# A change to a kernel

A Trainium2 kernel in raw Bass. Each change is traced through the code before it is run; then its result is given, and at the end why.

## The inputs

From the reference program:

~~~python
D_MODEL = 1024
BATCH = 1
SEQ = 2048
DEPTH = 2
GRID_W = 64
CTX_LEN = 256
N_EVEN = (DEPTH + 1) // 2
N_ODD = DEPTH // 2
EPS = 1e-6
GLA_HEADS = 4
GLA_DK = 64
GLA_DV = 128
GLA_GATE_RANK = 16
GLA_TAU = 16.0
GLA_CHUNK = 64
MLA_HEADS = 4
MLA_Q_RANK = 256
MLA_KV_RANK = 128
MLA_NOPE = 128
MLA_ROPE = 64
MLA_V = 128
ROPE_BASE = 10000.0
Q_BLOCK = 128
FOURIER_GROUPS = 4
FOURIER_GW = D_MODEL // FOURIER_GROUPS
D_FF = 2816
N_EXPERTS = 8
TOP_K = 2
D_FF_EXPERT = 3584
IN_SPLITS = (GLA_HEADS * GLA_DK, GLA_HEADS * GLA_DK, GLA_HEADS * GLA_DV, GLA_GATE_RANK, GLA_GATE_RANK,
             GLA_HEADS * GLA_DV, MLA_Q_RANK, MLA_KV_RANK, MLA_ROPE)
D_IN = (2 * GLA_HEADS * GLA_DK + 2 * GLA_HEADS * GLA_DV + 2 * GLA_GATE_RANK
        + MLA_Q_RANK + MLA_KV_RANK + MLA_ROPE)
MIX_WIDTH = GLA_HEADS * GLA_DV + MLA_HEADS * MLA_V
kernel_name = "hybrid_gla_mla_fnet_moe_dit"
~~~

The reference program's inputs, by name, type and shape:

~~~text
x: float32 [1, 2048, 1024]
c: float32 [1, 1024]
ctx: float32 [1, 256, 1024]
c_ctx: float32 [1024]
w_mod: float32 [2, 1024, 6144]
b_mod: float32 [2, 6144]
g_mix_pre: float32 [2, 1024]
g_mix_post: float32 [2, 1024]
g_ffn_pre: float32 [2, 1024]
g_ffn_post: float32 [2, 1024]
e_w_in: float32 [1, 1024, 2016]
e_w_gate_f: float32 [1, 16, 256]
e_b_gate_f: float32 [1, 256]
e_w_gate_b: float32 [1, 16, 256]
e_b_gate_b: float32 [1, 256]
e_gla_norm: float32 [1, 128]
e_q_norm: float32 [1, 256]
e_w_uq: float32 [1, 256, 768]
e_kv_norm: float32 [1, 128]
e_w_ukv: float32 [1, 128, 1024]
e_w_o: float32 [1, 1024, 1024]
e_w1: float32 [1, 1024, 2816]
e_w3: float32 [1, 1024, 2816]
e_w2: float32 [1, 2816, 1024]
o_w_o: float32 [1, 1024, 1024]
o_w_router: float32 [1, 1024, 8]
o_w1: float32 [1, 8, 1024, 3584]
o_w3: float32 [1, 8, 1024, 3584]
o_w2: float32 [1, 8, 3584, 1024]
~~~

## The kernel

This version passes the check below. Parts that the changes do not touch are left out, as marked.

~~~python
from contextlib import ExitStack
import numpy as np
import concourse.bass as bass
from concourse import mybir
F32 = mybir.dt.float32
U32 = mybir.dt.uint32
I32 = mybir.dt.int32
ALU = mybir.AluOpType
ACT = mybir.ActivationFunctionType
AXX = mybir.AxisListType.X
P = 128
BANK = 512
# ... lines 13 to 16 left out
NT = SEQ // P
# ... lines 18 to 23 left out
QR, KVR, ROPE, NOPE = 256, 128, 64, 128
# ... lines 25 to 43 left out
    def psum(self, name, shape, dt=F32):
# ... lines 45 to 53 left out
def enter(nc, cc, w_mod, b_mod, g_mix_pre, g_ffn_pre, g_mix_post, g_ffn_post, src, w, dst, ident_d, cols_d, gate_d):
    NB = 4
    blocks = [(b * BANK, min(D_IN, (b + 1) * BANK)) for b in range(NB)]
    WIDE = 4 * BANK
    RING = 5
# ... lines 59 to 64 left out
    with ExitStack() as ctx:
# ... lines 66 to 78 left out
        ident = m.sbuf("ident", [P, P])
# ... lines 80 to 95 left out
        x_in = [m.sem(f"x_in{s}") for s in range(2)]
# ... lines 97 to 101 left out
        squared, rooted, inverted, xn_done, tr_done = (m.sem(n) for n in ("squared", "rooted", "inverted", "xn_done", "tr_done"))
# ... lines 103 to 110 left out
        def _(sp):
# ... lines 112 to 123 left out
            sp.dma_start(ident[:, :], ident_d).then_inc(small_in, 16)
# ... lines 125 to 129 left out
            for n in range(2):
                sp.dma_start(X[:, n], rows(src, n)).then_inc(x_in[n], 16)
# ... lines 132 to 143 left out
            for n in range(NA):
                if n + 2 < NA:
                    sp.wait_ge(xn_done, n + 1)
                    sp.dma_start(X[:, n % 2], rows(src, n + 2)).then_inc(x_in[n % 2], 16)
# ... lines 148 to 170 left out
        def _(pe):
            pe.wait_ge(small_in, 64)
            nc.tensor.transpose(psX[:, 0:2 * KD], cin[:, :], ident[0:2 * KD, 0:2 * KD])
            nc.tensor.transpose(psX[:, 2 * KD:6 * KD], vec[:, :], ident[0:4 * KD, 0:4 * KD]).then_inc(t_done, 1)
# ... lines 175 to 210 left out
            def transposes(n):
# ... lines 212 to 217 left out
                last.then_inc(tr_done, 1)
# ... lines 219 to 244 left out
        def _(act):
# ... lines 246 to 248 left out
            def norm(n):
                act.wait_ge(x_in[n % 2], 16 * (n // 2 + 1))
                if n >= 2:
                    act.wait_ge(tr_done, n - 1)
# ... lines 253 to 255 left out
            def front(n):
                c = 1 if n < NC else 0
                act.wait_ge(tr_done, n + 1)
# ... lines 259 to 293 left out
        def _(dve):
# ... lines 295 to 308 left out
            def columns(grp):
# ... lines 310 to 321 left out
                if q:
                    if grp == 1:
                        dve.wait_ge(post_in, 16 * 8)
                    for j in range(2):
                        at = 32 * (2 * (q - 1) + j)
# ... lines 327 to 333 left out
            def front(n):
                c = 1 if n < NC else 0
                dve.wait_ge(tr_done, n + 1)
# ... lines 337 to 377 left out
def dense(nc, mix_d, w_o, x0_d, gate0, cols, w1, w3, w2, gate1, x1_d, x2_d, ident_d, HX, clear):
    F = w1.shape[2]
    FW = 2 * P
    FC = F // FW
    NB = SEQ // BANK
    TB = BANK // P
    HB = BANK // 2
    HK = KD // 2
    N = FC * NB
    RING = 3
    WRING = 3
    PAIRS = TB // 2
    LOW = 7
    PER = PAIRS * LOW
# ... lines 392 to 396 left out
    with ExitStack() as ctx:
        m = Memory(nc, ctx, "de")
        BIG = m.sbuf("big", [P, NT, D])
        TX = m.sbuf("tx", [P, 3, HK * HB])
# ... lines 401 to 406 left out
        ident = m.sbuf("ident", [P, P])
        mod = m.sbuf("mod", [P, 2, KD])
# ... lines 409 to 414 left out
        HM = [BIG[:, 10 + s].rearrange("p (k n) -> p k n", k=KD) for s in range(2)]
# ... lines 416 to 427 left out
        const_in, ident_in, g1_in, eps_set = (m.sem(n) for n in ("const_in", "ident_in", "g1_in", "eps_set"))
# ... lines 429 to 458 left out
        def plain(n):
            return n % FC == FC - 1
# ... lines 461 to 480 left out
        def _(sp):
# ... lines 482 to 505 left out
            def load_x1(t):
                if t == NT - 1:
                    sp.wait_ge(prod_done, PROD * 2 * N)
# ... lines 509 to 515 left out
            sp.dma_start(ident[:, :], ident_d).then_inc(ident_in, 16)
# ... lines 517 to 522 left out
            sp.dma_start(mod[:, :, :], cols).then_inc(const_in, 16)
# ... lines 524 to 562 left out
        def _(pe):
# ... lines 564 to 594 left out
            def up(u):
# ... lines 596 to 601 left out
                if u % (2 * FC) == 0:
                    pe.wait_ge(ht_a, min(TB * (p + 1), NT))
                    pe.wait_ge(ht_v, min(TB * (p + 1), NT))
# ... lines 605 to 633 left out
            def down(n):
# ... lines 635 to 644 left out
                if plain(n):
                    pe.wait_ge(a_done, MULT * (n + 1))
                    for j in range(2 * TB):
# ... lines 648 to 671 left out
            for n in range(1, N):
# ... lines 673 to 675 left out
            down(N - 1)
        @block.scalar
        def _(act):
            act.wait_ge(eps_set, 1)
            def take_mix(n):
# ... lines 681 to 683 left out
                nc.scalar.activation(HM[n % 2][:, 4:8], PS[:, 1].rearrange("p (k n) -> p k n", k=4), ACT.Copy).then_inc(hm_a, 1)
# ... lines 685 to 697 left out
            def modulate(n):
                act.wait_ge(xt_done, n + 1)
                act.wait_ge(const_in, 32)
                for k in range(4, 8):
                    last = nc.scalar.activation(XT[n // TB][:, k, n % TB * P:(n % TB + 1) * P], PS[:, turn_bank(n) + 1, (k - 4) * P:(k - 3) * P],
                                                ACT.Identity, bias=mod[:, 0, k:k + 1], scale=mod[:, 1, k:k + 1])
# ... lines 704 to 719 left out
            def norm_y(t):
                act.wait_ge(y_added, whole((t // TB + 1) * FC) - 2 * TB + 2 * (t % TB) + 2)
                if t:
                    act.wait_ge(sq_y, t)
                    act.wait_ge(sq_x, max(0, t - 1))
                nc.scalar.activation(junk, YA[:, t], ACT.Square, accum_out=stat[:, 1, 0, t:t + 1]).then_inc(sq_y, 1)
                act.wait_ge(sq_y, t + 1)
                nc.scalar.activation(stat[:, 1, 1, t:t + 1], stat[:, 1, 0, t:t + 1], ACT.Sqrt, bias=eps[:, 0:1], scale=1.0 / D).then_inc(root_y, 1)
            def norm_x(t):
                act.wait_ge(summed, t + 1)
                nc.scalar.activation(junk, rx(t), ACT.Square, accum_out=stat[:, 1, 3, t:t + 1]).then_inc(sq_x, 1)
                act.wait_ge(sq_x, t + 1)
                nc.scalar.activation(stat[:, 1, 4, t:t + 1], stat[:, 1, 3, t:t + 1], ACT.Sqrt, bias=eps[:, 0:1], scale=1.0 / D).then_inc(root_x, 1)
# ... lines 733 to 742 left out
            for n in range(N):
# ... lines 744 to 749 left out
                if t is not None:
                    norm_x(t)
                keep(2 * n + 1)
# ... lines 753 to 763 stand in the diff
            def take_mix(n):
                dve.wait_ge(mt_done, n + 1)
                if n >= 2:
                    dve.wait_ge(o_done, n - 1)
                nc.vector.tensor_copy(HM[n % 2][:, 0:4], PS[:, 0].rearrange("p (k n) -> p k n", k=4)).then_inc(hm_v, 1)
# ... lines 769 to 784 left out
            def modulate(n):
                dve.wait_ge(xt_done, n + 1)
                for k in range(4):
                    last = nc.vector.tensor_scalar(XT[n // TB][:, k, n % TB * P:(n % TB + 1) * P], PS[:, turn_bank(n), k * P:(k + 1) * P],
                                                   mod[:, 1, k:k + 1], mod[:, 0, k:k + 1], ALU.mult, ALU.add)
                last.then_inc(ht_v, 1)
            def token_sum(p, q):
                if q == 0:
                    dve.wait_ge(ht_a, TB * (p + 1))
                    dve.wait_ge(ht_v, TB * (p + 1))
# ... lines 795 to 803 left out
            def combine(u):
                n, w = u // 2, u % 2
                T, S = TMP[:, w], TMP[:, 0]
                following = (u + 1) // (2 * FC) if (u + 1) % (2 * FC) == 0 and u + 1 < 2 * N else None
# ... lines 808 to 844 left out
                product(P4)
                nc.vector.tensor_tensor(T[:, 2], T[:, 2], PS[:, 3, 0:HB], ALU.subtract).then_inc(comb, 1)
                if w:
                    made(C21)
# ... lines 849 to 857 stand in the diff
                        out, old = YA[:, p * TB + j // 2, j % 2 * BANK:(j % 2 + 1) * BANK], ACC[j // 4 * LOW + 1 + j % 4]
                        if j % 4 == 0:
                            dve.wait_ge(y_whole, 4 * (p * PAIRS + j // 4 + 1))
                    else:
                        out = old = ACC[j]
                    if c == 0:
                        if p and j == 0:
                            dve.wait_ge(y_whole, 4 * PAIRS * p)
                        nc.vector.tensor_copy(out, PS[:, 4 + i % 4]).then_inc(y_added, 1)
                    else:
                        nc.vector.tensor_tensor(out, PS[:, 4 + i % 4], old, ALU.add).then_inc(y_added, 1)
            def add_x(t):
                dve.wait_ge(root_y, t + 1)
                nc.vector.reciprocal(stat[:, 1, 2, t:t + 1], stat[:, 1, 1, t:t + 1]).then_inc(inv_y, 1)
                dve.wait_ge(inv_y, t + 1)
                nc.vector.scalar_tensor_tensor(YA[:, t], YA[:, t], stat[:, 1, 2, t:t + 1], G[:, :], ALU.mult, ALU.mult).then_inc(scaled, 1)
                dve.wait_ge(scaled, t + 1)
                dve.wait_ge(x1_in[t % RING], 16 * (t // RING + 1))
                nc.vector.tensor_tensor(rx(t), rx(t), YA[:, t], ALU.add).then_inc(summed, 1)
            def norm_x(t):
                dve.wait_ge(root_x, t + 1)
                nc.vector.reciprocal(stat[:, 1, 5, t:t + 1], stat[:, 1, 4, t:t + 1]).then_inc(inv_x, 1)
                dve.wait_ge(inv_x, t + 1)
                nc.vector.tensor_scalar(YA[:, t], rx(t), stat[:, 1, 5, t:t + 1], None, ALU.mult).then_inc(normed, 1)
            take_mix(0)
            for n in range(NT):
# ... lines 884 to 888 left out
                if n == TB:
# ... lines 890 to 892 left out
            for n in range(N):
# ... lines 894 to 900 left out
                    dve.wait_ge(g1_in, 16)
                t = settled_beside(n, 1)
                if t is not None:
                    add_x(t)
# ... lines 905 to 916 stand in the diff
            pool.memset(ZERO[:, :], 0.0).then_inc(zero_set, 1)
            pool.wait_ge(zero_set, 1)
            def weight_sums(u):
# ... lines 920 to 959 left out
            for n in range(N):
                if n + 1 < N:
                    weight_sums(2 * n + 2)
                if plain(n):
                    for r in range(PAIRS):
                        pool.wait_ge(y_added, whole(n) - PER + (r + 1) * LOW)
# ... lines 966 to 969 left out
                if n + 1 < N:
# ... lines 971 to 975 left out
def mla_prepare(nc, proj_d, q_norm, kv_norm, rope_tok, ident_d, ckvT, krT, ckv, cqT):
    W = D_IN - COL_CQ
    KV, KR = COL_CKV - COL_CQ, COL_KR - COL_CQ
    RING = 4
    with ExitStack() as ctx:
# ... lines 981 to 983 left out
        N = m.sbuf("n", [P, 2, QR])
# ... lines 985 to 990 left out
        ident = m.sbuf("ident", [P, P])
# ... lines 992 to 996 left out
        const_in, rt_in, eps_set = m.sem("const_in"), m.sem("rt_in"), m.sem("eps_set")
        x_in = [m.sem(f"x_in{s}") for s in range(RING)]
        squared, rooted, inverted, parts = (m.sem(n) for n in ("squared", "rooted", "inverted", "parts"))
        ready, tr_done, out_a, out_v = (m.sem(n) for n in ("ready", "tr_done", "out_a", "out_v"))
        block = ctx.enter_context(nc.Block())
        @block.sync
        def _(sp):
            def load(n):
# ... lines 1005 to 1007 left out
                sp.dma_start(X[:, n % RING], rows(proj_d[:, COL_CQ:D_IN], n)).then_inc(x_in[n % RING], 16)
            load(0)
            sp.dma_start(ident[:, :], ident_d).then_inc(const_in, 16)
# ... lines 1011 to 1017 left out
        def _(act):
            act.wait_ge(const_in, 48)
            act.wait_ge(eps_set, 1)
            def square(n):
                x = X[:, n % RING]
                act.wait_ge(x_in[n % RING], 16 * (n // RING + 1))
# ... lines 1024 to 1028 left out
            def take(n):
                act.wait_ge(tr_done, n + 1)
                for k in range(2):
                    nc.scalar.activation(cqT[:, k, n * P:(n + 1) * P], psT[:, n % 2, k * P:(k + 1) * P], ACT.Copy, scale=qn[:, k:k + 1])
                nc.scalar.activation(krT[:, n * P:(n + 1) * P], psR[:, n % 2, 0:P], ACT.Copy).then_inc(out_a, 1)
            square(0)
            square(1)
            for n in range(NA):
                if n + 2 < NA:
                    square(n + 2)
                take(n)
        @block.vector
        def _(dve):
            nc.vector.memset(eps[:, :], EPS).then_inc(eps_set, 1)
            dve.wait_ge(const_in, 48)
            def normalise(n):
# ... lines 1045 to 1050 left out
                if n >= 2:
                    dve.wait_ge(tr_done, n - 1)
# ... lines 1053 to 1064 left out
            def take(n):
                dve.wait_ge(tr_done, n + 1)
                nc.vector.tensor_copy(ckvT[:, n * P:(n + 1) * P], psK[:, n % 2, 0:P]).then_inc(out_v, 1)
# ... lines 1068 to 1073 left out
        def _(pe):
            pe.wait_ge(const_in, 48)
            for n in range(NA):
# ... lines 1077 to 1084 left out
                nc.tensor.transpose(psR[:, s, 0:P], RD[:, s].rearrange("p a n -> p (a n)"), ident[:, :]).then_inc(tr_done, 1)
def mla_attend(nc, w_uqT, w_uq_rope, w_ukT, w_ukv, rope_feat, ident_d, ckvT, krT, ckv, cqT, mix_d, w2_d, wt_d):
# ... lines 1087 to 1092 left out
    NB = SEQ // BANK
# ... lines 1094 to 1096 left out
    RING = 3
    HB = BANK // 2
    FC = w2_d.shape[1] // (2 * P)
    PIECES = NE * FC * 2
    PER_T = PIECES // NT
    with ExitStack() as ctx:
# ... lines 1103 to 1108 left out
        ident = m.sbuf("ident", [P, P])
# ... lines 1110 to 1125 left out
        key_in, const_in = m.sem("key_in"), m.sem("const_in")
# ... lines 1127 to 1149 left out
        def _(sp):
# ... lines 1151 to 1155 left out
            sp.dma_start(ident[:, :], ident_d).then_inc(const_in, 16)
# ... lines 1157 to 1197 left out
        def _(pe):
# ... lines 1199 to 1235 left out
            def rotary(u, c):
                t, h = u // HEADS, u % HEADS
                a, z = chunks[c]
                half = slice(c % 2 * ROPE, (c % 2 + 1) * ROPE)
                nc.tensor.matmul(ps[:, c, 0:z - a], QRA[half, h, t * P:(t + 1) * P], krT[half, a:z], start=False, stop=True).then_inc(s_done, 1)
# ... lines 1241 to 1365 left out
def gla(nc, proj_d, w_gate, b_gate, cum_d, rest_d, mask_d, ident_d, g, mix_d):
# ... lines 1367 to 1379 left out
    with ExitStack() as ctx:
# ... lines 1381 to 1400 left out
        ident = m.sbuf("ident", [P, P])
# ... lines 1402 to 1410 left out
        first_in, const_in, gates_in, mask_in, gain_in = (m.sem(n) for n in ("first_in", "const_in", "gates_in", "mask_in", "gain_in"))
        wg_zeroed, zeroed, ones_set = (m.sem(n) for n in ("wg_zeroed", "zeroed", "ones_set"))
        x_in = [m.sem(f"x_in{s}") for s in range(2)]
# ... lines 1414 to 1430 left out
        def _(sp):
            sp.dma_start(ident[:, :], ident_d).then_inc(first_in, 16)
# ... lines 1433 to 1440 left out
            for t in range(NA):
# ... lines 1442 to 1444 left out
                sp.dma_start(X[:, t % 2], rows(proj_d[:, COL_Q:COL_V], t)).then_inc(x_in[t % 2], 16)
# ... lines 1446 to 1575 left out
        def _(act):
# ... lines 1577 to 1594 left out
            def take(t):
                act.wait_ge(ds_done, t + 1)
                b = slot_b(2 * t)
                nc.scalar.activation(S[0:C, 2 * t:2 * t + 2].rearrange("p c h v -> p c (h v)"), psS[0:C, :], ACT.Copy)
                nc.scalar.activation(S[C:P, b:b + 2].rearrange("p c h v -> p c (h v)"), psS[C:P, :], ACT.Copy).then_inc(ds_out, 1)
# ... lines 1600 to 1626 left out
        def _(dve):
# ... lines 1628 to 1644 left out
            def scale(t):
                dve.wait_ge(x_in[t % 2], 16 * (t // 2 + 1))
# ... lines 1647 to 1702 left out
            def add(i):
                ps, o = psS if i % 2 else psT, O[:, backward[i] - NC]
                dve.wait_ge(outer_done, i + 1)
                nc.vector.tensor_tensor(o, o, ps[:, 0], ALU.add).then_inc(summed, 1)
# ... lines 1707 to 1734 left out
        def _(pool):
# ... lines 1736 to 1738 left out
            for t in range(NA):
                pool.wait_ge(x_in[t % 2], 16 * (t // 2 + 1))
# ... lines 1741 to 1757 left out
def fourier(nc, HX, tw1_d, tw2_d, dft_d, alt_d, wa_d, wb_d, x_d, order_d, gate, cols_mix, cols, w_router, iota_d, tri_d, ones_d, rows_d, level_d, x_out, xs_d,
# ... lines 1759 to 1763 left out
    BLOCKS = (ROWS_A, ROWS_B, ROWS_C)
    TILES = [(b, t) for b, n in enumerate(BLOCKS) for t in range(n // P)]
    MIRROR = [not (b == 1 and t >= 2) for b, t in TILES]
    FIRST = [sum(2 if r else 1 for r in MIRROR[:i]) for i in range(len(TILES) + 1)]
    with ExitStack() as ctx:
# ... lines 1769 to 1781 left out
        ident = m.sbuf("ident", [P, P])
        mod = m.sbuf("mod", [P, 2, KD])
# ... lines 1784 to 1822 left out
        w_in, const_in, tw2_in, set_up = (m.sem(n) for n in ("w_in", "const_in", "tw2_in", "set_up"))
# ... lines 1824 to 1829 left out
        x_in = [m.software_sem(f"x_in{s}") for s in range(4)]
        sq_y, root_y, inv_y, scaled, summed = (m.sem(n) for n in ("sq_y", "root_y", "inv_y", "scaled", "summed"))
        sq_x, root_x, inv_x, normed, tr_done, ht_a, ht_v = (m.sem(n) for n in ("sq_x", "root_x", "inv_x", "normed", "tr_done", "ht_a", "ht_v"))
        x_stored = [m.sem(f"x_stored{s}") for s in range(4)]
        route_in, l_done, routed, r_done, pos_made, step, total_done, gate_exp, counts_made, gap_made, reached, segs_done, edges_set, turned, past_set, list_done = (
# ... lines 1835 to 1843 left out
        def _(sp):
# ... lines 1845 to 1853 left out
            sp.dma_start(ident[:, :], ident_d).then_inc(const_in, 16)
            sp.dma_start(G[:, :], gate.rearrange("(a n) -> a n", a=1).to_broadcast([P, D])).then_inc(const_in, 16)
            sp.dma_start(mod[:, :, :], cols).then_inc(const_in, 16)
# ... lines 1857 to 1871 left out
        def _(pool):
            pool.wait_ge(const_in, 96)
            pool.wait_ge(f_done, PA)
            def gather(o):
                for i in range(FIRST[o], FIRST[o + 1]):
# ... lines 1877 to 1879 left out
                    pool.indirect_dma_start(out=X[i % 4], out_offset=None, in_=x_d,
                                            in_offset=bass.IndirectOffsetOnAxis(ap=ORD[:, i:i + 1], axis=0)).then_inc(x_in[i % 4], 16)
# ... lines 1882 to 1899 left out
        def _(pe):
# ... lines 1901 to 1918 left out
            def first(ch):
                cs = slice(ch * P, (ch + 1) * P)
                pe.wait_ge(fold, FOLDS * (ch + 1))
                for r in range(2):
                    at = 2 - 2 * r
# ... lines 1924 to 1975 left out
            def transposes(i):
# ... lines 1977 to 1982 left out
                last.then_inc(tr_done, 1)
            def logits(o):
                pe.wait_ge(ht_a, FIRST[o + 1])
                pe.wait_ge(ht_v, FIRST[o + 1])
# ... lines 1987 to 2049 left out
            nc.tensor.transpose(psU[0:SEGS, 0, 1, 1:2], DIF[:, :], ident[0:1, 0:1]).then_inc(turned, 1)
# ... lines 2051 to 2055 left out
        def _(act):
# ... lines 2057 to 2059 left out
            def take(ch, at, n_rows, bank):
                act.wait_ge(f_done, seen[0] + 1)
                seen[0] += 1
                nc.scalar.activation(PQ[:, ch, :, at:at + n_rows], psA[:, bank % 2, 0:2 * n_rows].rearrange("p (c n) -> p c n", c=2),
                                     ACT.Copy, scale=modm[:, 1, ch:ch + 1]).then_inc(f_out, 1)
# ... lines 2065 to 2075 left out
            def norms(o):
                for i in range(FIRST[o], FIRST[o + 1]):
                    act.wait_ge(y_made, 2 * o + 2)
                    if i:
                        act.wait_ge(sq_y, i)
                        act.wait_ge(sq_x, max(0, FIRST[o]))
# ... lines 2082 to 2089 left out
            def modulate(o):
                for i in range(FIRST[o], FIRST[o + 1]):
                    act.wait_ge(tr_done, i + 1)
# ... lines 2093 to 2127 left out
        def _(dve):
# ... lines 2129 to 2133 left out
            half = 0.5 ** 0.5
# ... lines 2135 to 2192 left out
            def norms(o):
                for i in range(FIRST[o], FIRST[o + 1]):
# ... lines 2195 to 2199 left out
                    dve.wait_ge(x_in[i % 4], 16 * (i // 4 + 1))
# ... lines 2201 to 2207 left out
            def modulate(i, o):
                dve.wait_ge(tr_done, i + 1)
# ... lines 2210 to 2220 left out
            def route(o):
                tiles = list(range(FIRST[o], FIRST[o + 1]))
# ... lines 2223 to 2313 left out
            for t, h in enumerate(HALVES):
# ... lines 2315 to 2320 left out
            dve.wait_ge(turned, 1)
# ... lines 2322 to 2334 left out
HALVES = (128, 144, 176, 224)
NS = len(HALVES)
# ... lines 2337 to 2345 left out
def job_table():
    sizes = [2 * h // UNIT for h in HALVES]
# ... lines 2348 to 2357 left out
def finish(nc, ys_d, POS, GK, x_d, order_d, gate, out):
    DEPTH = 6
    with ExitStack() as ctx:
# ... lines 2361 to 2368 left out
        const_in, order_in, eps_set = m.sem("const_in"), m.sem("order_in"), m.sem("eps_set")
        y_in = [m.software_sem(f"y_in{s}") for s in range(DEPTH)]
        x_in = [m.sem(f"x_in{s}") for s in range(DEPTH)]
# ... lines 2372 to 2376 left out
        def _(sp):
            sp.dma_start(ORD[:, :], order_d).then_inc(order_in, 16)
            sp.dma_start(G[:, :], gate.rearrange("(a n) -> a n", a=1).to_broadcast([P, D])).then_inc(const_in, 16)
            for t in range(NT):
                if t >= DEPTH:
                    sp.wait_ge(stored[t % DEPTH], 16 * (t // DEPTH))
                sp.dma_start(X[:, t % DEPTH], rows(x_d, t)).then_inc(x_in[t % DEPTH], 16)
        @block.gpsimd
        def _(pool):
            def gather(t):
                if t >= DEPTH:
                    pool.wait_ge(summed, t - DEPTH + 1)
                for k in range(2):
                    pool.indirect_dma_start(out=Y[:, t % DEPTH, k], out_offset=None, in_=ys_d,
                                            in_offset=bass.IndirectOffsetOnAxis(ap=POS[:, k, t:t + 1], axis=0)).then_inc(y_in[t % DEPTH], 16)
# ... lines 2392 to 2394 left out
            for t in range(NT):
                pool.wait_ge(summed, t + 1)
                pool.indirect_dma_start(out=out, out_offset=bass.IndirectOffsetOnAxis(ap=ORD[:, t:t + 1], axis=0),
# ... lines 2398 to 2417 left out
        def _(dve):
# ... lines 2419 to 2425 left out
            for t in range(NT):
# ... lines 2427 to 2434 left out
                dve.wait_ge(x_in[s], 16 * (t // DEPTH + 1))
                nc.vector.tensor_tensor(X[:, s], X[:, s], Y[:, s, 1], ALU.add).then_inc(summed, 1)
def experts(nc, xs_d, cols, ident_d, w1, w3, w2, wt, CT, GG, GK, ys_d):
    F = w1.shape[2]
    FW = 2 * P
    FC = F // FW
# ... lines 2441 to 2446 stand in the diff
    with ExitStack() as ctx:
        m = Memory(nc, ctx, "ex")
        XT = m.sbuf("xt", [P, 2, KD, TILES * P])
        TX = m.sbuf("tx", [P, 2, 4, HK, HM])
        X = m.sbuf("x", [P, TILES, D])
        ident = m.sbuf("ident", [P, P])
        mod = m.sbuf("mod", [P, 2, KD])
# ... lines 2454 to 2462 left out
        TMP = m.sbuf("tmp", [P, 2, 4, HM])
        A = m.sbuf("a", [P, 2, 2 * HM])
        PS = m.psum("ps", [P, 8, BANK])
        const_in, share, share_made = (m.sem(n) for n in ("const_in", "share", "share_made"))
        passed_sp, passed_pool, passed_act, passed_pe, passed_dve = (m.sem(n) for n in ("passed_sp", "passed_pool", "passed_act", "passed_pe", "passed_dve"))
        w1_in, w3_in, w2_in = ([m.sem(f"{n}{s}") for s in range(2)] for n in ("w1_in", "w3_in", "w2_in"))
        x_in, tr_done, half_a, half_v, t_made = (m.sem(n) for n in ("x_in", "tr_done", "half_a", "half_v", "t_made"))
# ... lines 2470 to 2475 left out
        y_done, y_added = ([m.sem(f"{n}{t}") for t in range(len(HALVES))] for n in ("y_done", "y_added"))
# ... lines 2477 to 2489 left out
        def listed(eng, what, j, most):
            return eng.value_load(CT[0:1, what, bass.ds(j, 1)], min_val=0, max_val=most)
# ... lines 2492 to 2495 left out
        def side(eng, j):
            return eng.snap((j & 1).with_bounds(min_val=0, max_val=1))
        def quarter(W, s, i, j):
# ... lines 2499 to 2506 stand in the diff
            wtv = wt.rearrange("e f p q n -> e f p q n")
# ... lines 2508 to 2521 stand in the diff
                sp.dma_start(W3[:, s], pick(w3v, e, s)).then_inc(w3_in[s], 16)
                load_low(e, s, s)
            for t, h in enumerate(HALVES):
                n, ahead = sized(sp, t)
                per, job = counts(h)
                with sp.Fori(0, n) as i:
                    j = sp.snap((i + ahead).with_bounds(min_val=0, max_val=JOBS))
                    e = listed(sp, 1, j, NE - 1)
                    def lifted(f, w):
                        sp.wait_ge(prod["p3"], (j * FC + f) * 2 + w + 3)
                        sp.sem_inc(passed_sp, 1)
                    def lowered(f):
                        sp.wait_ge(y_added[t], i * job + (f + 1) * per + 1)
                        sp.sem_inc(passed_sp, 1)
                    def at(f):
                        return sp.snap(f.with_bounds(min_val=2, max_val=FC - 1))
                    def replace(f, s, up, f_up, low, f_low):
                        lifted(f, 0)
                        sp.dma_start(W1[:, s], pick(w1v, up, f_up)).then_inc(w1_in[s], 16)
# ... lines 2541 to 2544 left out
                        sp.dma_start(W3[:, s], pick(w3v, up, f_up)).then_inc(w3_in[s], 16)
                    sp.wait_ge(tr_done, j * (2 * TILES) + 2 * TILES)
                    sp.sem_inc(passed_sp, 1)
                    load_x(sp.snap((j + 1).with_bounds(min_val=1, max_val=JOBS)))
                    replace(0, 0, e, 2, None, None)
                    with sp.Fori(0, (FC - 4) // 2) as q:
                        for s in range(2):
                            f = q * 2 + (s + 1)
                            replace(f, 1 - s, e, at(f + 2), e, at(f + 1))
# ... lines 2554 to 2559 left out
                    sp.sem_inc(passed_sp, 1)
                    y0 = sp.snap(((j & 1) * YW).with_bounds(min_val=0, max_val=YW))
                    wide = [p for p in outs(h) if p[0] == 1 and p[3] == 0]
                    tails = [p for p in outs(h) if p[0] > 1]
                    pieces = 2 + len(wide) + len(tails)
                    for r in range(2):
                        at_r = sp.snap((row + r * P).with_bounds(min_val=0, max_val=ROWS_END + r * P))
                        if pieces == 2:
                            for c in range(2):
                                sp.dma_start(ys_d[bass.ds(at_r, P), c * BANK:(c + 1) * BANK], YO[:, r, c]).then_inc(stored, 16)
                        else:
                            sp.dma_start(ys_d[bass.ds(at_r, P), :], YO[:, r].rearrange("p c n -> p (c n)")).then_inc(stored, 16)
                    for c, r0, rows_n, c0, width, place in wide:
                        at_r = sp.snap((row + r0).with_bounds(min_val=0, max_val=ROWS_END + r0))
                        sp.dma_start(ys_d[bass.ds(at_r, P), :], YA[:, bass.ds(y0 + place, D)]).then_inc(stored, 16)
                    for g, r0, rows_n, c0, width, place in tails:
                        at_r = sp.snap((row + r0).with_bounds(min_val=0, max_val=ROWS_END + r0))
                        view = ys_d[bass.ds(at_r, rows_n), :].rearrange("t (g n) -> g t n", g=g)
                        for c in range(2 if pieces == 3 else 1):
                            some = g // 2 if pieces == 3 else g
                            sp.dma_start(view[c * some:(c + 1) * some], YA[c * some * rows_n:(c + 1) * some * rows_n, bass.ds(y0 + place, width)]).then_inc(stored, 16)
                    load_low(after, 1, 1)
                    sp.wait_ge(stored, j * 64 + 64)
                    sp.sem_inc(y_free, 1)
            n, ahead = sized(sp, len(HALVES) - 1)
            for s in range(2):
                for w, per_pair in ((w1_in, 16), (w3_in, 16), (w2_in, 32)):
                    sp.wait_ge(w[s], (n + ahead) * (per_pair * FC // 2) + per_pair)
                    sp.sem_inc(passed_sp, 1)
            sp.wait_ge(x_in, (n + ahead) * (16 * TILES) + 16 * TILES)
            sp.sem_inc(passed_sp, 1)
        @block.gpsimd
        def _(pool):
# ... lines 2593 to 2634 left out
            pool.sem_inc(c_made, 1)
            for w in range(2):
                weight_sums(w, 0, w, 0)
            for t, h in enumerate(HALVES):
# ... lines 2639 to 2652 left out
                            step(q * 2 + s, 1 - s, j * (FC // 2) + (q + s))
                    for f in range(FC - 2, FC):
                        step(f, 1 - f % 2, j * (FC // 2) + (f + 1) // 2)
        @block.tensor
        def _(pe):
            pe.sem_inc(prod["p3"], 2)
            pe.wait_ge(const_in, 32)
            def half_turn(x, j):
                t, c = x // 2, x % 2
                bank = x if isinstance(j, int) else 7
                if isinstance(j, int):
                    pe.wait_ge(x_in, 16 * TILES)
                else:
                    pe.wait_ge(x_in, j * (16 * TILES) + 16 * TILES)
                    pe.wait_ge(half_a if c == 0 else half_v, j * TILES + (t if c == 0 else t + 1))
# ... lines 2668 to 2675 stand in the diff
                if t:
                    pe.wait_ge(y_added[t - 1], n * job + 1)
                    pe.sem_inc(passed_pe, 1)
                n, ahead = sized(pe, t)
                parts = outs(h)
                per, job = counts(h)
                with pe.Fori(0, n) as i:
                    j = pe.snap((i + ahead).with_bounds(min_val=0, max_val=JOBS))
                    at = side(pe, j)
                    def tokens(a, b):
                        return [XT[:, bass.ds(at, 1), a * HK + k, b * h:(b + 1) * h].rearrange("p a n -> p (a n)") for k in range(HK)]
                    def token_sum(q):
                        return [TX[:, bass.ds(at, 1), q, k, 0:h].rearrange("p a n -> p (a n)") for k in range(HK)]
                    def up(g, s, w, hooks):
# ... lines 2690 to 2703 left out
                        if hooks:
                            half_turn(hooks[2 * w], j + 1)
# ... lines 2706 to 2714 left out
                        if hooks:
                            half_turn(hooks[2 * w + 1], j + 1)
# ... lines 2717 to 2719 left out
                    def lower(f, s, pair):
                        plain = isinstance(f, int) and f == FC - 1
# ... lines 2722 to 2726 left out
                        if plain:
# ... lines 2728 to 2739 left out
                        for o, products in enumerate(whole):
                            at_o = bank(o)
                            if plain:
# ... lines 2743 to 2756 left out
                    def chunk(f, s, n, hooks=()):
                        g = pe.snap((j * FC + f).with_bounds(min_val=0, max_val=JOBS * FC))
                        for w in range(2):
                            pe.wait_ge((w1_in, w3_in)[w][s], pairs(n) * 16 + 16)
                            pe.sem_inc(passed_pe, 1)
# ... lines 2762 to 2769 left out
                    for f in range(FC - 4, FC):
                        chunk(f, f % 2, f // 2, hooks=TURNS.get(f, ()))
                    lower(FC - 1, (FC - 1) % 2, pairs((FC - 1) // 2))
        @block.scalar
        def _(act):
            act.wait_ge(const_in, 32)
            def take(x, j, at):
                t, bank = x // 2, x if isinstance(j, int) else 7
                act.wait_ge(tr_done, x + 1 if isinstance(j, int) else j * (2 * TILES) + x + 1)
                for k in range(4, 8):
                    out = XT[:, at if isinstance(at, slice) else bass.ds(at, 1), k, t * P:(t + 1) * P].rearrange("p a n -> p (a n)")
# ... lines 2781 to 2788 stand in the diff
                    j = act.snap((i + ahead).with_bounds(min_val=0, max_val=JOBS))
                    other = act.snap(((j + 1) & 1).with_bounds(min_val=0, max_val=1))
                    def keep(g, w):
# ... lines 2792 to 2805 left out
                    def chunk(f, hooks=()):
# ... lines 2807 to 2811 left out
                        if hooks:
                            take(hooks[1], j + 1, other)
                        silu(g, "c12", 1)
                        keep(g, 1)
                        if hooks:
                            take(hooks[3], j + 1, other)
# ... lines 2818 to 2822 left out
        def _(dve):
            dve.sem_inc(comb["c21"], 1)
            dve.sem_inc(comb["c22"], 1)
            dve.sem_inc(comb["c12"], 1)
            dve.sem_inc(a_first, 1)
            dve.sem_inc(a_second, 1)
            for t in range(len(HALVES)):
                dve.sem_inc(y_added[t], 1)
            dve.wait_ge(const_in, 32)
            def take(x, j, at):
                t, bank = x // 2, x if isinstance(j, int) else 7
                dve.wait_ge(tr_done, x + 1 if isinstance(j, int) else j * (2 * TILES) + x + 1)
                for k in range(4):
                    out = XT[:, at if isinstance(at, slice) else bass.ds(at, 1), k, t * P:(t + 1) * P].rearrange("p a n -> p (a n)")
                    last = nc.vector.tensor_scalar(out, PS[:, bank, k * P:(k + 1) * P], mod[:, 1, k:k + 1], mod[:, 0, k:k + 1], ALU.mult, ALU.add)
                last.then_inc(half_v, 1)
            def sum_parts(j, at, step):
                early = isinstance(j, int)
# ... lines 2841 to 2856 stand in the diff
                        last = nc.vector.tensor_tensor(out(0, k), quarter(0, 1, k), quarter(0, 0, k), ALU.subtract)
# ... lines 2858 to 2863 stand in the diff
                            dve.wait_ge(a_part, j * 2 + 1)
                        last = nc.vector.tensor_tensor(out(1, k), quarter(1, 1, k), out(0, k), ALU.subtract)
                        if k == HK - 1:
                            last.then_inc(a_part, 1)
                    else:
                        if k == 0:
                            dve.wait_ge(a_part, j * 2 + 2)
                        last = nc.vector.tensor_tensor(out(3, k), out(1, k), quarter(1, 0, k), ALU.subtract)
# ... lines 2872 to 2879 stand in the diff
                    made(part)
            nc.vector.reciprocal(GK[:, 0], GG[:, 2]).then_inc(share, 1)
            dve.wait_ge(share, 1)
            nc.vector.tensor_tensor(GK[:, 1], GG[:, 1], GK[:, 0], ALU.mult).then_inc(share_made, 1)
            dve.wait_ge(share_made, 1)
            dve.sem_inc(y_free, 2)
            for t, h in enumerate(HALVES):
# ... lines 2887 to 2889 left out
                with dve.Fori(0, n) as i:
# ... lines 2891 to 2893 left out
                    def combine(g, w, hooks):
# ... lines 2895 to 2913 left out
                        if hooks:
                            half = hooks[2 * w]
                            take(half, j + 1, other)
# ... lines 2917 to 2937 left out
                    def add(f, step=None):
                        first, plain = isinstance(f, int) and f == 0, isinstance(f, int) and f == FC - 1
                        whole = 4 if plain else LOW
                        if step is not None:
                            following = dve.snap((j + 1).with_bounds(min_val=1, max_val=JOBS))
                            parts_made = sum_parts(following, other, step)
                        if first:
                            dve.wait_ge(c_made, j * 4 + 1)
                            dve.wait_ge(y_free, j + 1)
                        done = i * job + f * per
                        for o in range(whole + len(parts)):
                            dve.wait_ge(y_done[t], done + (o + 1))
                            if o < whole:
                                width = BANK
                                out = YO[:, o // 2, o % 2] if plain else YM[:, o]
                                if plain:
                                    dve.wait_ge(c_made, j * 4 + (o + 2))
                            else:
                                cols_n, r0, rows_n, c0, width, place = parts[o - whole]
                                out = YA[:, bass.ds(y0 + place, width)]
                            new = PS[:, 4 + o % 3, 0:width]
                            if first:
                                nc.vector.tensor_copy(out, new).then_inc(y_added[t], 1)
                            else:
                                nc.vector.tensor_tensor(out, new, out, ALU.add).then_inc(y_added[t], 1)
                            if step is not None:
                                for part in range(8 * o // per, 8 * (o + 1) // per):
                                    parts_made(part)
# ... lines 2966 to 2978 left out
def build(nc, a, out):
    def scratch(name, shape):
        return nc.dram_tensor(name, shape, F32).ap()
    cols = scratch("cols", [2, 2, P, 2, 2, KD])
# ... lines 2983 to 2990 left out
    ident = a["ident"]
    enter(nc, a["cc"], a["w_mod"], a["b_mod"], a["g_mix_pre"], a["g_ffn_pre"], a["g_mix_post"], a["g_ffn_post"], a["xall"], a["e_w_in"], proj,
          ident, cols, gate)
    gla(nc, proj, (a["e_w_gate_f"], a["e_w_gate_b"]), (a["e_b_gate_f"], a["e_b_gate_b"]), (a["cum_f"], a["cum_b"]),
        (a["rest_f"], a["rest_b"]), a["mask"], ident, a["e_gla_norm"], mix)
    with ExitStack() as ctx:
# ... lines 2997 to 2999 left out
        mla_prepare(nc, proj, a["q_norm"], a["e_kv_norm"], a["rope_tok"], ident, ckvT, krT, ckv, cqT)
        mla_attend(nc, a["w_uqT"], a["w_uq_rope"], a["w_ukT"], a["e_w_ukv"], a["rope_feat"], ident, ckvT, krT, ckv, cqT, mix, a["o_w2"], wt)
    with ExitStack() as ctx:
# ... lines 3003 to 3006 left out
        with ExitStack() as inner:
            HX = Memory(nc, inner, "hx").sbuf("h", [P, NT, D])
            dense(nc, mix, a["e_w_o"], x[0], gate[0, 0], cols[0, 1, :, 0], a["e_w1"], a["e_w3"], a["e_w2"], gate[0, 1], x[1], x[2], ident, HX,
# ... lines 3010 to 3015 left out
def constants():
# ... lines 3017 to 3024 left out
    taken = np.cumsum(jobs * sizes, 0) - jobs * sizes
# ... lines 3026 to 3031 left out
    half = ROPE // 2
# ... lines 3033 to 3043 left out
    for d, upto, after in (("f", j <= i, j > i), ("b", j >= i, j < i)):
# ... lines 3045 to 3077 left out
def kernel(**inputs):
# ... lines 3079 to 3092 left out
    turned = rope[:, :, swap]
# ... lines 3094 to 3110 left out
~~~

## The check

Each version is built for the chip and then run in the instruction-level simulator with its race detector on. The run must end, and the outputs must be finite and agree with the reference within bounds. A version can fail by a data race, a semaphore race, a deadlock, NaN or inf, wrong values, a read of memory that it has not written, or a refusal by the build. The simulator fills memory that was never written with NaN and refuses most reads of bytes that still belong to an earlier tile. The race detector takes semaphore waits and drains, with what follows from them, as order. Queue order serves between TensorE's matmuls and transposes, except in the row-tile case below; on another engine it does not order a compute instruction's write after an earlier compute instruction's read, whatever the distance. It also counts as data races, when nothing orders them, two engines on one PSUM bank and 32-partition quadrant, reads included; two matmuls from different row tiles of one tiling mode into one bank and quadrant; and two Pool instructions in which different Q7 cores both read or both write the same 16 partitions, the cores being counted from each operand's start partition. A wait on an engine's compute instruction covers its earlier compute instructions. Most reads of SBUF or PSUM bytes last written under another tensor's name are refused, padding included.

## Change 1, to the kernel above

~~~diff
--- before.py
+++ after.py
@@ -753,11 +753,14 @@
                 t = settled_beside(n, 0)
                 if t is not None:
                     norm_y(t)
-            norm_y(NT - TB)
-            for t in range(NT - TB, NT):
-                if t + 1 < NT:
-                    norm_y(t + 1)
-                norm_x(t)
+            norm_y(NT - 4)
+            norm_y(NT - 3)
+            norm_x(NT - 4)
+            norm_y(NT - 2)
+            norm_x(NT - 3)
+            norm_y(NT - 1)
+            norm_x(NT - 2)
+            norm_x(NT - 1)
         @block.vector
         def _(dve):
             nc.vector.memset(eps[:, :], EPS).then_inc(eps_set, 1)
@@ -849,9 +852,9 @@
                     hidden(4, 1, 0, 2, T[:, 2])
                 if following:
                     token_sum(following, 3)
-            def add(n):
+            def add(n, some=None):
                 c, p = n % FC, n // FC
-                for j in range(2 * TB if plain(n) else PER):
+                for j in some or range(2 * TB if plain(n) else PER):
                     i = whole(n) + j
                     dve.wait_ge(y_done, i + 1)
                     if plain(n):
@@ -905,12 +908,17 @@
                 t = settled_beside(n, 2)
                 if t is not None:
                     norm_x(t)
-            add(N - 1)
-            add_x(NT - TB)
-            for t in range(NT - TB, NT):
-                if t + 1 < NT:
-                    add_x(t + 1)
-                norm_x(t)
+            add(N - 1, range(0, 4))
+            add_x(NT - 4)
+            add(N - 1, range(4, 6))
+            add_x(NT - 3)
+            add(N - 1, range(6, 8))
+            norm_x(NT - 4)
+            add_x(NT - 2)
+            norm_x(NT - 3)
+            add_x(NT - 1)
+            norm_x(NT - 2)
+            norm_x(NT - 1)
             dve.wait_ge(normed, NT)
         @block.gpsimd
         def _(pool):
@@ -2441,6 +2449,7 @@
     HK = KD // 2
     HM = max(HALVES)
     TILES = -(-2 * HM // P)
+    FIRST = 2 * HALVES[0] // P
     LOW = 7
     YW = (2 * HM - 2 * P) * D // P
     TURNS = {FC - 4: tuple(range(TILES)), FC - 3: tuple(range(TILES, 2 * TILES))}
@@ -2499,8 +2508,6 @@
             return W[:, s, j * HK:(j + 1) * HK, i * P:(i + 1) * P]
         @block.sync
         def _(sp):
-            sp.dma_start(ident[:, :], ident_d).then_inc(const_in, 16)
-            sp.dma_start(mod[:, :, :], cols).then_inc(const_in, 16)
             w1v = w1.rearrange("e (k p) (f n) -> e f p k n", p=P, n=FW)
             w3v = w3.rearrange("e (k p) (f n) -> e f p k n", p=P, n=FW)
             w2v = w2.rearrange("e (f h p) n -> e f p h n", p=P, h=2)
@@ -2508,14 +2515,17 @@
             def pick(view, e, f):
                 at = slice(f, f + 1) if isinstance(f, int) else bass.ds(f, 1)
                 return view[bass.ds(e, 1), at].rearrange("a b p k n -> p (a b k) n")
-            def load_x(j):
+            def load_x(j, tiles=TILES):
                 row = listed(sp, 0, j, ROWS_END)
-                for t in range(TILES):
+                for t in range(tiles):
                     sp.dma_start(X[:, t], xs_d[bass.ds(sp.snap((row + t * P).with_bounds(min_val=0, max_val=ROWS_END + t * P)), P), :]).then_inc(x_in, 16)
             def load_low(e, f, s):
                 sp.dma_start(W2[:, s], pick(w2v, e, f)).then_inc(w2_in[s], 16)
                 sp.dma_start(WT[:, s], pick(wtv, e, f)).then_inc(w2_in[s], 16)
-            load_x(0)
+            load_x(0, FIRST)
+            sp.sem_inc(x_in, 16 * (TILES - FIRST))
+            sp.dma_start(ident[:, :], ident_d).then_inc(const_in, 16)
+            sp.dma_start(mod[:, :, :], cols).then_inc(const_in, 16)
             e = listed(sp, 1, 0, NE - 1)
             for s in range(2):
                 sp.dma_start(W1[:, s], pick(w1v, e, s)).then_inc(w1_in[s], 16)
@@ -2668,8 +2678,9 @@
                 for k in range(4):
                     last = nc.tensor.transpose(PS[:, bank, k * P:(k + 1) * P], X[:, t, (4 * c + k) * P:(4 * c + k + 1) * P], ident[:, :])
                 last.then_inc(tr_done, 1)
-            for x in range(2 * TILES):
+            for x in range(2 * FIRST):
                 half_turn(x, 0)
+            pe.sem_inc(tr_done, 2 * (TILES - FIRST))
             pe.wait_ge(half_v, TILES)
             pe.sem_inc(passed_pe, 1)
             for t, h in enumerate(HALVES):
@@ -2781,8 +2792,9 @@
                     last = nc.scalar.activation(out, PS[:, bank, (k - 4) * P:(k - 3) * P], ACT.Identity,
                                                 bias=mod[:, 0, k:k + 1], scale=mod[:, 1, k:k + 1])
                 last.then_inc(half_a, 1)
-            for x in range(1, 2 * TILES, 2):
+            for x in range(1, 2 * FIRST, 2):
                 take(x, 0, slice(0, 1))
+            act.sem_inc(half_a, TILES - FIRST)
             for t, h in enumerate(HALVES):
                 n, ahead = sized(act, t)
                 with act.Fori(0, n) as i:
@@ -2841,16 +2853,18 @@
                 half = dve.value_load(CT[0:1, 2, 0:1], min_val=0, max_val=HM) if early else listed(dve, 2, j, HM)
                 pick = at if isinstance(at, slice) else bass.ds(at, 1)
                 tiles = TILES if early else j * TILES + TILES
+                wide = HALVES[0] if early else HM
                 if step == 0:
-                    dve.wait_ge(half_a, tiles)
-                    dve.sem_inc(passed_dve, 1)
                     dve.wait_ge(half_v, tiles)
                     dve.sem_inc(passed_dve, 1)
+                    if not early:
+                        dve.wait_ge(half_a, tiles)
+                        dve.sem_inc(passed_dve, 1)
                 def quarter(a, b, k):
-                    cols_b = bass.ds(half, HM) if b else slice(0, HM)
+                    cols_b = bass.ds(half, wide) if b else slice(0, wide)
                     return XT[:, pick, a * HK + k, cols_b].rearrange("p a n -> p (a n)")
                 def out(q, k):
-                    return TX[:, pick, q, k].rearrange("p a n -> p (a n)")
+                    return TX[:, pick, q, k, 0:wide].rearrange("p a n -> p (a n)")
                 def made(part):
                     k = part % HK
                     if step == 0 and part < HK:
@@ -2858,6 +2872,9 @@
                         if k == HK - 1:
                             last.then_inc(a_part, 1)
                     elif step == 0:
+                        if early and k == 0:
+                            dve.wait_ge(half_a, tiles)
+                            dve.sem_inc(passed_dve, 1)
                         nc.vector.tensor_tensor(out(2, k), quarter(1, 1, k), quarter(0, 1, k), ALU.subtract)
                     elif part < HK:
                         if k == 0:
@@ -2872,8 +2889,9 @@
                         if k == HK - 1:
                             last.then_inc(t_made, 1)
                 return made
-            for x in range(0, 2 * TILES, 2):
+            for x in range(0, 2 * FIRST, 2):
                 take(x, 0, slice(0, 1))
+            dve.sem_inc(half_v, TILES - FIRST)
             for step in range(2):
                 made = sum_parts(0, slice(0, 1), step)
                 for part in range(2 * HK):
~~~

### Trace

1. The diff, hunk by hunk.
 - `dense`, scalar tail: the loop over `norm_y`/`norm_x` becomes eight calls.
 - `dense`, `add(n, some=None)`: takes a range of `j`.
 - `dense`, vector tail: `add(N - 1)` is split into j 0-3, 4-5 and 6-7 among `add_x` and `norm_x`.
 - `experts`: `FIRST = 2 * HALVES[0] // P`.
 - SP: `ident` and `mod` loads move after `load_x(0, FIRST)`, and `sp.sem_inc(x_in, 16 * (TILES - FIRST))` is added.
 - PE: first turns run over `2 * FIRST`, then `pe.sem_inc(tr_done, 2 * (TILES - FIRST))`.
 - ACT: takes are shortened, then `act.sem_inc(half_a, TILES - FIRST)`.
 - DVE `sum_parts`: width `wide`, and the early `half_a` wait is moved.
 - DVE: takes are shortened, then `dve.sem_inc(half_v, TILES - FIRST)`.

2. Constants: HM = 224, TILES = ceil(448/128) = 4, FIRST = 256/128 = 2. The first job's half turns are x = 0..3 (were 0..7). PSUM banks 0..3 are used, since `bank = x` for an int j.

3. Dense ACT tail. NT = 16, TB = 4. The old loop gave y12, y13, x12, y14, x13, y15, x14, x15. The new list is identical, so nothing changes there.

4. Dense DVE tail: can the split deadlock?
 - `norm_y(t)` waits `y_added` at the end value minus 8 plus 2*(t%4)+2. So t = 12 needs j 0-1, t = 13 needs 0-3, t = 14 needs 0-5 and t = 15 needs 0-7.
 - DVE adds 0-3, then `add_x(12)` waits `root_y` 13, which ACT's `norm_y(12)` supplies from j 0-1.
 - DVE adds 4-5, then `add_x(13)` waits `root_y` 14. `norm_y(13)` needs j 0-3 and `sq_x` 12, both earlier.
 - DVE adds 6-7, then `norm_x(12)` waits `root_x` 13. ACT's `norm_x(12)` needs `summed` 13, already given by `add_x(12)`.
 - `add_x(14)` needs `root_y` 15, which follows `norm_x(12)` on ACT with j 0-5 added. `add_x(15)` needs j 0-7 and `sq_x` 14, from ACT's `norm_x(13)` after `summed` 14.
 No cycle.

5. Does a split range lose a wait or an index? `if j % 4 == 0: dve.wait_ge(y_whole, ...)` fires at j = 0 and j = 4, the first element of `range(4, 6)`. j = 6, 7 follow the j = 4 wait on the same queue. `i = whole(n) + j` keeps the PSUM bank and `y_done` count. `range(0, 4)` is truthy, so `some or` selects it. `YA[:, 12]` is scaled by `add_x(12)` while j 4-7 write tiles 14-15, which is disjoint. For x1, `norm_x(12)` still precedes `add_x(15)`. Closed.

6. `x_in`. PE waits `16 * TILES` = 64. Sources before that: two DMAs of 16 and `sem_inc` of 32. The increment of 32 may arrive first, but 64 still needs both DMAs in full, so no subset meets it. `load_x(j + 1)` for job 1 waits `tr_done` 8, so its increments come later, provided `tr_done` is sound. The final wait `(n + ahead) * 64 + 64` still counts right. The later `ident` load is covered by `const_in` 32 on PE.

7. `half_a` and `half_v`. ACT gives 2 by activations (x = 1, 3) plus 2 by `sem_inc`. DVE waits 4, so all are needed whatever their order. `half_v` is the same: 2 takes plus 2, and both `pe.wait_ge(half_v, TILES)` and the DVE wait ask for 4. Loop waits of the form `j * TILES + t` with j = 1 start at 4. Closed by the totals.

8. Moved `half_a` wait. Step 0 with part < HK reads `quarter(0, 1, k)` and `quarter(0, 0, k)`, that is k = 0..3, written by DVE's own takes and covered by `half_v` 4. The first read of k = 4..7 is `out(2, 0)`, and `if early and k == 0` puts the wait just before it. Step 1 comes later on the same queue. Closed.

9. Width. `wide` = 128 early: quarters read columns 0..127 and half..half+127. With half = 128 these are columns of tiles 0 and 1, both written. `token_sum` reads `0:h`, 128 columns for the first size. The runtime start has a bound of 224, and 224 + 128 is within 512. Would a first job of a larger size read unwritten columns? Job 0 is of the first size when `sized` gives t = 0 a positive count. Those lines are left out, and the verdict does not rest on them.

10. `tr_done`. The new pair is `last.then_inc(tr_done, 1)` inside `half_turn` for x = 0..3, then `pe.sem_inc(tr_done, 2 * (TILES - FIRST))`, that is +4. Waiters for job 0 are `wait_ge(tr_done, x + 1)`: DVE waits 1 and 3, ACT waits 2 and 4. Unlike step 7, these are partial counts. Can the +4 meet them?
 - Between the last transpose and the `sem_inc` there is no wait and no drain. `half_turn(x, 0)` with an int j waits only for `x_in`, so PE's sequencer can put all sixteen transposes into its 64-deep queue and go on.
 - The Trainium skill's PSUM page states that a semaphore increment carried by a sequencer-only instruction can fire while the earlier matmul is still in flight, since the sequencer waits only for dispatch.
 - Schedule: x = 0's transposes run, the others are queued, and the +4 lands. `tr_done` is then at least 4, and all four waits pass. DVE's `take(2, ...)` reads bank 2 and ACT's `take(3, ...)` reads bank 3 before PE has filled them.
 So the wait for 1 can be met by the first transpose or by the +4, and the waits for 2, 3 and 4 likewise have several sets of increments.

11. Does something printed order the +4? `pe.wait_ge(half_v, TILES)` stands after it, not before. Other printed `sem_inc` lines either come before any engine increment of that semaphore (`prod["p3"]`, `comb`, `y_added`) or follow a wait, as with `y_free` after `stored`. None is a precedent for a trailing count with partial waiters. An increment processed in completion order behind the transposes would make all four waits safe; the Trainium skill says the opposite of trailing sequencer instructions.

12. Other uses of `tr_done`: SP waits 8 for job 0, the full sum of 4 + 4, and loop values from 9 up continue correctly. Only the first four partial waits are exposed.

13. Weighing. The dense reorder, the narrowed sums, and the `x_in`, `half_a` and `half_v` fills all hold by order or by full totals. The fault is `pe.sem_inc(tr_done, ...)` behind in-flight transposes, with waits for 1 to 4 that it can meet alone. It follows from the issue rule on any schedule without a drain and is first met at DVE's and ACT's initial takes. The bank reads against PE writes are its consequence, so a semaphore race is the likelier first report. The remaining doubt is whether the simulator puts that increment in completion order behind PE's work, which would let the version pass.

Verdict before the run: it fails with a semaphore race (chance of passing: 42 in 100).

### Result

The version read memory that it had not written, or went out of bounds.

~~~text
RuntimeError: Attempt to read data for psum tensor ex_ps (id: 18) accessed memory that's potentially conflicting with
  - fo_psA (line 45, 
~~~

## Trying a fix

Step 10 found this fault. The refused read of `ex_ps`, on bytes still held by `fo_psA`, fits `take(0, ...)` or `take(1, ...)` passing on the early +4. Giving the +4 before the transposes, and raising the job-0 waits by it, needs no wait on PE.

~~~diff
--- before.py
+++ after.py
@@ -2679,7 +2679,7 @@
                     last = nc.tensor.transpose(PS[:, bank, k * P:(k + 1) * P], X[:, t, (4 * c + k) * P:(4 * c + k + 1) * P], ident[:, :])
                 last.then_inc(tr_done, 1)
+            pe.sem_inc(tr_done, 2 * (TILES - FIRST))
             for x in range(2 * FIRST):
                 half_turn(x, 0)
-            pe.sem_inc(tr_done, 2 * (TILES - FIRST))
             pe.wait_ge(half_v, TILES)
             pe.sem_inc(passed_pe, 1)
@@ -2787,5 +2787,5 @@
             def take(x, j, at):
                 t, bank = x // 2, x if isinstance(j, int) else 7
-                act.wait_ge(tr_done, x + 1 if isinstance(j, int) else j * (2 * TILES) + x + 1)
+                act.wait_ge(tr_done, x + 1 + 2 * (TILES - FIRST) if isinstance(j, int) else j * (2 * TILES) + x + 1)
                 for k in range(4, 8):
                     out = XT[:, at if isinstance(at, slice) else bass.ds(at, 1), k, t * P:(t + 1) * P].rearrange("p a n -> p (a n)")
@@ -2844,5 +2844,5 @@
             def take(x, j, at):
                 t, bank = x // 2, x if isinstance(j, int) else 7
-                dve.wait_ge(tr_done, x + 1 if isinstance(j, int) else j * (2 * TILES) + x + 1)
+                dve.wait_ge(tr_done, x + 1 + 2 * (TILES - FIRST) if isinstance(j, int) else j * (2 * TILES) + x + 1)
                 for k in range(4):
                     out = XT[:, at if isinstance(at, slice) else bass.ds(at, 1), k, t * P:(t + 1) * P].rearrange("p a n -> p (a n)")
~~~

The job-0 takes now wait for 5 to 8, and 4 of that is the increment made first, so each wait needs the transposes up to its own half turn. The total stays 8 for SP and the later jobs. The remaining risk is a second fault hidden by the first: the `sem_inc` on the DMA semaphore `x_in`, or a read of banks 4 to 7, which the shortened first turns no longer fill. The printed reads of those banks follow writes, so passing is likelier. Chance of passing: 72 in 100.

The patched version passed the check.

The patched version passed, which confirms that the early +4 was the fault (not run on a chip). The patch cures it: the 4 comes first, and the job-0 waits of 5 to 8 each need their own half turn. It adds no wait and keeps every part of the change. Step 10 names `take(2, ...)` and `take(3, ...)`, but the takes of x = 0 and x = 1 were exposed too.

## Why change 1 failed

The rule that decides is the one step 10 takes from the Trainium skill's PSUM page: a sequencer instruction waits for earlier work to be dispatched, not completed. Before the change every count of `tr_done` rode on a transpose, so a wait for `x + 1` was met by completed half turns alone.

A run on a chip could be harmed too: by that page takes could read stale banks, or collide with PE's writes.

The trace in hindsight. Steps 10 to 12 found the cause; step 13 went wrong: "so a semaphore race is the likelier first report". It assumed the race report would precede the read check. The stated check refuses most reads of bytes "last written under another tensor's name", and these transposes are the first printed writes of `PS` banks 0 to 3 in `experts`, so a premature `take` is such a read.

Step 11 says other printed `sem_inc` lines precede the engine's increments or follow a wait. The new `x_in`, `half_a` and `half_v` ones do neither; full-total waits protect them, as steps 6 and 7 show.

Step 13's "on any schedule" overstates step 10's "can fire".

To carry over. When a count is topped up by a bare `sem_inc`, before or behind the engine work, check every waiter below the full total: unless its wait is raised by the top-up, or a drain or a wait that covers the work stands between the work and the top-up, the top-up can meet it before the work completes. If the waiter then reads PSUM that earlier code used under another name, expect the refused read.
